# A change to a kernel

A Trainium2 kernel in Tile for eight cores. Each change is traced through the code before it is run; then its result is given, and at the end why.

## The inputs

From the reference program:

~~~python
D_MODEL = 1024
BATCH = 1
SEQ = 256
DEPTH = 2
CHUNK = 64
QBLOCK = 128
HEAD_DIM = 64
N_GROUPS = 4
GROUP_HEADS = D_MODEL // (N_GROUPS * HEAD_DIM)
GROUP_WIDTH = GROUP_HEADS * HEAD_DIM
D_MIX = N_GROUPS * GROUP_WIDTH
IDX_HEADS = 8
IDX_DIM = 32
TOPK_MAX = 256
T5_BUCKETS = 32
T5_MAX_DIST = 128
Q_LORA = 192
KV_LORA = 128
MLA_NOPE = HEAD_DIM
MLA_ROPE = HEAD_DIM // 2
MLA_V = HEAD_DIM
ROPE_THETA = 10000.0
LEFT_CHUNKS = 8
MAX_REL = 256
N_EXPERTS = 64
TOP_K = 8
D_EXPERT = D_MODEL // 4
D_SHARED = D_EXPERT
ROUTED_SCALE = 2.5
ALPHA = (2 * DEPTH) ** 0.25
BETA = (8 * DEPTH) ** -0.25
LN_EPS = 1e-5
RMS_EPS = 1e-6
IN_SIZES = (3 * GROUP_WIDTH, GROUP_HEADS, 3 * GROUP_WIDTH, IDX_HEADS * IDX_DIM, IDX_DIM, IDX_HEADS,
            Q_LORA, KV_LORA, MLA_ROPE, 3 * GROUP_WIDTH)
IN_SPLITS = tuple(int(v) for v in np.cumsum(IN_SIZES)[:-1])
D_IN = sum(IN_SIZES)
kernel_name = 'hybrid_fox_dsa_mla_chunkband_moe_deepnorm'
_drawn_inputs = setup_float32
def setup_float32(seed: int = 0) -> dict:
    key = jax.random.key(0)
    ks = jax.random.split(key, 20)
    def nrm(k, shape, scale):
        return jax.random.normal(k, shape, jnp.float32) * scale
    return {
        'x': nrm(ks[0], (BATCH, SEQ, D_MODEL), 1.0),
        'w_in': nrm(ks[1], (DEPTH, D_MODEL, D_IN), D_MODEL ** -0.5),
        'b_forget': jax.random.uniform(ks[2], (DEPTH, GROUP_HEADS), jnp.float32, 1.0, 4.0),
        'mla_q_norm': 1.0 + nrm(ks[3], (DEPTH, Q_LORA), 0.02),
        'mla_kv_norm': 1.0 + nrm(ks[4], (DEPTH, KV_LORA), 0.02),
        'w_mla_uq': nrm(ks[5], (DEPTH, Q_LORA, GROUP_HEADS * (MLA_NOPE + MLA_ROPE)), Q_LORA ** -0.5),
        'w_mla_ukv': nrm(ks[6], (DEPTH, KV_LORA, GROUP_HEADS * (MLA_NOPE + MLA_V)), KV_LORA ** -0.5),
        't5_rel_bias': nrm(ks[7], (T5_BUCKETS, GROUP_HEADS), 0.5),
        'chunk_rel_bias': nrm(ks[8], (DEPTH, GROUP_HEADS, 2 * MAX_REL + 1), 0.5),
        'w_out': nrm(ks[9], (DEPTH, D_MIX, D_MODEL), BETA * D_MIX ** -0.5),
        'ln1_g': 1.0 + nrm(ks[10], (DEPTH, D_MODEL), 0.02),
        'ln1_b': nrm(ks[11], (DEPTH, D_MODEL), 0.02),
        'w_router': nrm(ks[12], (DEPTH, D_MODEL, N_EXPERTS), D_MODEL ** -0.5),
        'router_bias': nrm(ks[13], (DEPTH, N_EXPERTS), 0.01),
        'w_exp_gu': nrm(ks[14], (DEPTH, N_EXPERTS, D_MODEL, 2 * D_EXPERT), D_MODEL ** -0.5),
        'w_exp_down': nrm(ks[15], (DEPTH, N_EXPERTS, D_EXPERT, D_MODEL), BETA * D_EXPERT ** -0.5),
        'w_sh_gu': nrm(ks[16], (DEPTH, D_MODEL, 2 * D_SHARED), D_MODEL ** -0.5),
        'w_sh_down': nrm(ks[17], (DEPTH, D_SHARED, D_MODEL), BETA * D_SHARED ** -0.5),
        'ln2_g': 1.0 + nrm(ks[18], (DEPTH, D_MODEL), 0.02),
        'ln2_b': nrm(ks[19], (DEPTH, D_MODEL), 0.02),
    }
def setup_float32(seed=0):
    import zlib
    import numpy as np
    out = dict(_drawn_inputs(seed))
    spreads = {}
    factors = {'mla_q_norm': 8.0, 'mla_kv_norm': 8.0}
    for name, (base, spread) in spreads.items():
        noise = np.random.default_rng([zlib.crc32(name.encode()), seed]).standard_normal(out[name].shape)
        drawn = base * np.exp(spread * noise) if base else spread * noise
        out[name] = __import__('jax').numpy.asarray(drawn.astype(out[name].dtype))
    for name, factor in factors.items():
        out[name] = (out[name] * factor).astype(out[name].dtype)
    return out
def setup_inputs():
    return {k: jnp.asarray(v).astype(jnp.bfloat16) for k, v in setup_float32(0).items()}
~~~

## The kernel

This version passes the check below. Parts that the changes do not touch are left out, as marked.

~~~python
import math
import ml_dtypes
import numpy as np
import concourse.bass as bass
from concourse import mybir
BF = mybir.dt.bfloat16
F32 = mybir.dt.float32
F16 = mybir.dt.float16
AF = mybir.ActivationFunctionType
OP = mybir.AluOpType
AX = mybir.AxisListType
CHIP = ("core_a", "core_b", "hbm")
HEAD = ("core_a", "core_b")
GROUPS = [list(range(8))]
NB = ml_dtypes.bfloat16
BIG = -1.0e30
NOSYNC = mybir.DependencyInfo(mybir.DependencyClass.NoSync, mybir.DependencyReason.DATA)
SYNC = mybir.DependencyInfo(mybir.DependencyClass.Sync, mybir.DependencyReason.DATA)
DEPTH = 2
ALPHA = (2 * DEPTH) ** 0.25
LN_EPS = 1e-5
RMS_EPS = 1e-6
CAP = 64
T5_RUNS = (
    [(15, 165), (14, 27), (13, 18), (12, 14), (11, 9), (10, 7), (9, 4), (8, 4)]
    + [(b, 1) for b in range(7, -1, -1)]
    + [(b, 1) for b in range(17, 24)]
    + [(24, 4), (25, 4), (26, 7), (27, 9), (28, 14), (29, 18), (30, 27), (31, 165)]
)
def input_shard_spec():
    return {
        "w_exp_gu": (None, CHIP, None, None),
        "w_exp_down": (None, CHIP, None, None),
        "w_mla_uq": (None, None, HEAD),
        "w_mla_ukv": (None, None, HEAD),
        "chunk_rel_bias": (None, HEAD, None),
        "b_forget": (None, HEAD),
        "t5_rel_bias": (None, HEAD),
    }
def _consts():
    i = np.arange(128)
    eye = np.eye(128)
    anti = eye[::-1]
    k = np.arange(256)
    tri = np.stack([-(128 * st + i[:, None] <= k[None, :]).astype(np.float64) for st in range(2)], 1)
    excl = (i[:, None] < i[None, :]).astype(np.float64)
    iota = np.broadcast_to(np.arange(1, CAP + 1), (128, CAP))
    gsum = (i[:, None] % 32 == i[None, :] % 32) / 1024.0
    g1 = np.zeros((128, 32))
    g3 = np.zeros((128, 2, 32))
    for p in range(128):
        r, t = divmod(p, 16)
        g1[p, 16 * (r % 2) + t] = 1.0
        for h in range(2):
            g3[p, h, 16 * h + t] = 1.0
    cb = np.concatenate([eye, anti, gsum, tri.reshape(128, 512), excl, iota, g1, g3.reshape(128, 64)], 1).astype(np.float16)
    mask = np.zeros((2, 128, 2, 256))
    for half in range(2):
        pos = 128 * half + i
        mask[half, :, 0] = np.where(k[None, :] <= pos[:, None], 0.0, BIG)
        mask[half, :, 1] = np.where(k[None, :] // 64 <= pos[:, None] // 64, 0.0, BIG)
    buckets = np.concatenate([np.full(n, b) for b, n in T5_RUNS])
    hot = np.zeros((2, 32, 384))
# ... lines 64 to 66 left out
    inv = 10000.0 ** (-np.arange(16, dtype=np.float32) / np.float32(16))
    ang = np.arange(256, dtype=np.float32)[:, None] * inv.astype(np.float32)[None, :]
    cos, sin = np.cos(ang).T, np.sin(ang).T
    rope = np.concatenate([cos, cos, -sin, sin], 0)
    f = np.zeros((2, 64, 384), np.float32)
    for half in range(2):
        f[half, :, 0:256] = rope * 1024.0
        f[half, :, 256:384] = rope[:, 128 * half : 128 * half + 128] * 96.0**-0.5
    return eye.astype(NB), cb, mask.reshape(2, 128, 512).astype(NB), hot.astype(NB), f
def kernel(tc, ins, outs):
    nc = tc.nc
# ... lines 78 to 83 left out
    f_d = nc.inline_tensor(f_np, name="cst_f")
    with (
        tc.sbuf_pool(name="cst", bufs=1) as cp,
        tc.sbuf_pool(name="wts", bufs=1) as wp,
        tc.sbuf_pool(name="exp", bufs=8) as ep,
        tc.sbuf_pool(name="per", bufs=1) as rp,
        tc.sbuf_pool(name="tmp", bufs=2) as sp,
        tc.psum_pool(name="ps", bufs=8) as pp,
    ):
        def bank(shape, dtype=F32):
            return pp.tile(shape, dtype, name="bank", tag="bank")
        table = [None, None]
        def load_table(name):
            p = nc.scalar.preload_act_table_set(name).ins
            if table[1] is not None:
                tc.add_manual_dep(p, table[1].name, NOSYNC, reason="table order")
            table[0] = p
        def act(*a, **k):
            i = nc.scalar.activation(*a, **k).ins
            tc.add_manual_dep(i, table[0].name, NOSYNC, reason="table order")
            table[1] = i
        hist = []
        gate = [None]
        def ld(o, i):
            d = nc.sync.dma_start(out=o, in_=i).ins
            size = int(np.prod(o.shape)) * 2
            left = 0
            for prev, sz in reversed(hist[10:]):
                left += sz
                if left > 900_000:
                    tc.add_manual_dep(d, prev.name, SYNC, reason="bounded queue")
                    break
            if gate[0] is not None:
                tc.add_manual_dep(d, gate[0].name, SYNC, reason="after the exchange")
            hist.append((d, size))
        x_in = ins["x"][0]
        xr = rp.tile([128, 2, 1024], BF, name="xr", tag="rA")
        eyeb = cp.tile([128, 128], BF, name="eyeb")
# ... lines 122 to 125 left out
        def scopy(o, i):
            tc.add_manual_dep(nc.scalar.copy(o, i).ins, table[0].name, NOSYNC, reason="table order")
        cb = cp.tile([128, 1184], F16, name="cb")
        eye, anti = cb[:, 0:128], cb[:, 128:256]
        tri = cb[:, 384:896].rearrange("p (s k) -> p s k", s=2)
        excl, iota1 = cb[:, 896:1024], cb[:, 1024:1088]
        g1 = cb[:, 1088:1120]
        g3 = cb[:, 1120:1184].rearrange("p (h m) -> p h m", h=2)
        maskt = cp.tile([128, 2, 256], BF, name="maskt")
        cf = cp.tile([128, 384], F32, name="cf")
        hot = cp.tile([32, 384], BF, name="hot")
        ones = cp.tile([128, 128], F16, name="ones")
        nc.gpsimd.memset(ones[:], 1.0)
        onesf = cp.tile([128, 128], F32, name="onesf")
        nc.gpsimd.memset(onesf[:], 1.0)
        eyef = cp.tile([128, 128], F32, name="eyef")
        gsum = cp.tile([128, 128], F32, name="gsum")
        eyef, gsum = eyef[:], gsum[:]
        def load_win_static(l):
            w = wp.tile([128, 8, 1257], BF, name="win")
            src = ins["w_in"][l].rearrange("(k p) c -> p k c", p=128)
            for dst, col, n in ((0, slice(1540, 1836), 296), (296, slice(1836, 2188), 352)):
                ld(w[:, :, dst : dst + n], src[:, :, col])
            return w
        win = load_win_static(0)
        pid = nc.partition_id()
# ... lines 152 to 156 left out
        def load_win(l, w):
            d = load_small(l)
            b3 = wp.tile([128, 3, 128], BF, name="band3")
# ... lines 160 to 162 left out
            src = ins["w_in"][l].rearrange("(k p) c -> p k c", p=128)
            def hd(base):
                return bass.ds(head * 64 + base, 64)
            pieces = (
                (1000, hd(2188), 64),
# ... lines 168 to 177 left out
            for dst, col, n in pieces:
                ld(w[:, :, dst : dst + n], src[:, :, col])
            return d
        def bcast_rows(t, src_row):
            ld(t, bass.AP(src_row.tensor, src_row.offset, [[256, 4], [0, 32], [1, 256]]))
        def load_small(l):
            d = {}
            uq1 = wp.tile([128, 128], BF, name="uq1")
            uq2 = wp.tile([128, 128], BF, name="uq2")
            ld(uq1[:, 0:96], ins["w_mla_uq"][l, 0:128, :])
            ld(uq2[64:128, 0:96], ins["w_mla_uq"][l, 128:192, :])
            ukv = wp.tile([128, 128], BF, name="ukv")
            ld(ukv[:], ins["w_mla_ukv"][l])
            g = wp.tile([128, 4], BF, name="gains")
# ... lines 192 to 195 left out
            d["raw"] = (uq1, uq2, ukv, g)
            return d
        def load_late(l):
            d = {}
            wo = wp.tile([128, 2, 1024], BF, name="wo")
            for gp in range(2):
                for gg in range(2):
                    ld(wo[64 * gg : 64 * gg + 64, gp, :], ins["w_out"][l, bass.ds(head * 64 + (2 * gp + gg) * 256, 64), :])
            d["wo"] = wo
            d["wr"] = wp.tile([128, 8, 64], BF, name="wr")
            ld(d["wr"][:], ins["w_router"][l].rearrange("(k p) e -> p k e", p=128))
            rb = wp.tile([32, 64], BF, name="rb")
            ld(rb[:], ins["router_bias"][l : l + 1, :].broadcast_to([32, 64]))
            d["rb"] = rb
            for n in ("ln1_g", "ln1_b", "ln2_g", "ln2_b"):
                d[n] = wp.tile([128, 256], BF, name=n, bufs=2)
                bcast_rows(d[n][:], ins[n][l])
            d["sgu"] = ep.tile([128, 8, 512], BF, name="sgu", tag="gu")
            src = ins["w_sh_gu"][l].rearrange("(k p) f -> p k f", p=128)
            for k in range(0, 8, 4):
                ld(d["sgu"][:, k : k + 4, :], src[:, k : k + 4, :])
            d["sdn"] = wp.tile([128, 2, 1024], BF, name="sdn")
            ld(d["sdn"][:], ins["w_sh_down"][l].rearrange("(k p) f -> p k f", p=128))
            return d
        def load_expert(l, e):
            gu = ep.tile([128, 8, 512], BF, name="gu", tag="gu")
            src = ins["w_exp_gu"][l, e].rearrange("(k p) f -> p k f", p=128)
            for k in range(0, 8, 4):
                ld(gu[:, k : k + 4, :], src[:, k : k + 4, :])
            dn = ep.tile([128, 2, 1024], BF, name="dn")
            ld(dn[:], ins["w_exp_down"][l, e].rearrange("(k p) f -> p k f", p=128))
            return gu, dn
        small = load_win(0, win)
        nc.gpsimd.dma_start(out=hot[:], in_=hot_d[bass.ds(half, 1), :, :].rearrange("o p k -> (o p) k"))
        t5c = cp.tile([32, 1], BF, name="t5c")
        nc.gpsimd.dma_start(out=t5c[:], in_=ins["t5_rel_bias"][:, :])
        epsr = cp.tile([128, 2], F32, name="epsr")
        nc.vector.memset(epsr[:, 0:1], RMS_EPS)
        nc.vector.memset(epsr[:, 1:2], LN_EPS)
        nc.gpsimd.tensor_copy(eyef[:], eye)
        nc.gpsimd.tensor_copy(gsum[:], cb[:, 256:384])
        xT0 = rp.tile([128, 8, 256], BF, name="xT0", tag="rB")
        for kt in range(8):
            tp = bank([128, 2, 128], BF)
            for t in range(2):
                nc.tensor.transpose(tp[:, t, :], xr[:, t, 128 * kt : 128 * kt + 128], eyeb[:])
            (nc.vector.tensor_copy if kt % 2 else scopy)(xT0[:, kt, :], tp[:].rearrange("p t q -> p (t q)"))
        xq = rp.tile([128, 8, 128], F16, name="xq")
        nc.vector.tensor_copy(xq[:], xT0[:, :, bass.ds(half * 128, 128)])
        mine = cp.tile([128, 2, 32], BF, name="mine")
# ... lines 246 to 248 left out
        xres = rp.tile([128, 256], F32, name="xres")
        late = load_late(0)
        experts = [load_expert(0, e) for e in range(8)]
        t5b = cp.tile([128, 256], BF, name="t5b")
        def t5_table():
            t5p = bank([1, 384])
            nc.tensor.matmul(t5p[:], lhsT=t5c[:], rhs=hot[:], start=True, stop=True)
            t5r = cp.tile([1, 384], BF, name="t5r")
            nc.scalar.copy(t5r[:], t5p[:])
            v = t5r[0:1, 0:1]
            nc.scalar.dma_start(out=t5b[:], in_=bass.AP(v.tensor, v.offset, [v.ap[0], [1, 128], [1, 256]]))
        def keys0(kt):
            return xT0[:, kt, :]
        def keyhalf0(kt, h):
            return xT0[:, kt, 128 * h : 128 * h + 128]
        keys, keyhalf = keys0, keyhalf0
        def layer_norm(resid, add_ps, g, b, dst):
            y = sp.tile([128, 256], F32, name="lny", bufs=1)
            st = sp.tile([128, 2], F32, name="lnst")
            nc.vector.scalar_tensor_tensor(y[:], resid, ALPHA, add_ps, op0=OP.mult, op1=OP.add, accum_out=st[:, 0:1])
            sq = sp.tile([128, 256], F32, name="lnsq", bufs=1)
            nc.scalar.activation(sq[:], y[:], AF.Square, accum_out=st[:, 1:2])
            mp = bank([128, 2])
            nc.tensor.matmul(mp[:], lhsT=gsum, rhs=st[:], start=True, stop=True)
            ms = sp.tile([128, 2], F32, name="lnms")
            nc.vector.tensor_copy(ms[:], mp[:])
            nv = sp.tile([128, 3], F32, name="lnnv")
            nc.vector.scalar_tensor_tensor(nv[:, 0:1], ms[:, 0:1], ms[:, 0:1], ms[:, 1:2], op0=OP.mult, op1=OP.subtract)
            act(nv[:, 1:2], nv[:, 0:1], AF.Ln, scale=-1.0, bias=epsr[:, 1:2])
            act(nv[:, 2:3], nv[:, 1:2], AF.Exp, scale=-0.5)
            t = sp.tile([128, 256], F32, name="lnt", bufs=1)
            nc.vector.scalar_tensor_tensor(t[:], y[:], ms[:, 0:1], g, op0=OP.subtract, op1=OP.mult)
            nc.vector.scalar_tensor_tensor(dst, t[:], nv[:, 2:3], b, op0=OP.mult, op1=OP.add)
        def transposed(src, hi, lo):
            tp = bank([128, 2, 128])
            for b in range(2):
                nc.tensor.transpose(tp[:, b, :], src[:, 128 * b : 128 * b + 128], eyef)
            nc.scalar.copy(hi[:], tp[:])
            if lo is not None:
                nc.vector.tensor_tensor(lo[:], tp[:], hi[:], OP.subtract)
        for l in range(DEPTH):
            with tc.sbuf_pool(name="attn", bufs=1, reuse_waits="tile") as ap:
                with tc.manual_schedule(engines={mybir.EngineType.PE}):
                    def proj_T(cols, rhs_of, width):
                        p = bank([128, width])
                        for kt in range(8):
                            r = rhs_of(kt)
                            for lo, n, col in cols:
                                o = p[lo : lo + n, :]
                                if len(r.shape) > 2:
                                    o = o.rearrange("p (h r t) -> p h r t", h=2, r=8)
                                nc.tensor.matmul(o, lhsT=win[:, kt, col : col + n], rhs=r, start=kt == 0, stop=kt == 7)
                        return p
                    nc.gpsimd.tensor_copy(win[:, :, 648:664], win[:, :, 632:648])
                    nc.gpsimd.tensor_copy(win[:, :, 664:680], win[:, :, 616:632])
                    uq1b, uq2b, ukvb, graw = small["raw"]
                    gf = wp.tile([128, 4], F32, name="gainsf")
                    nc.gpsimd.tensor_copy(gf[:, 0:1], graw[:, 0:1])
                    nc.gpsimd.tensor_copy(gf[64:128, 1:2], graw[64:128, 1:2])
                    nc.gpsimd.tensor_copy(gf[:, 2:4], graw[:, 2:4])
                    uq1 = wp.tile([128, 128], F32, name="uq1f")
                    uq2 = wp.tile([128, 128], F32, name="uq2f")
                    ukv = wp.tile([128, 128], F32, name="ukvf")
                    for dst, raw, lo in ((uq1, uq1b, 0), (uq2, uq2b, 64)):
                        nc.gpsimd.tensor_copy(dst[lo:128, 0:96], raw[lo:128, 0:96])
# ... lines 314 to 316 left out
                    bandT = ap.tile([128, 2, 128], BF, name="bandT")
# ... lines 318 to 320 left out
                    ikT = ap.tile([128, 256], F32, name="ikT")
                    nc.scalar.copy(ikT[:], pD[:])
                    iqT = ap.tile([128, 2, 128], F32, name="iqT")
# ... lines 324 to 329 left out
                    iw = ap.tile([128, 8], F32, name="iw")
                    nc.vector.tensor_scalar(iw[:], pW[:], 8.0**-0.5 * 32.0**-0.5, None, OP.mult)
                    score = ap.tile([128, 256], F32, name="score")
                    for j in range(4):
# ... lines 334 to 336 left out
                        rl = ap.tile([128, 2, 256], F32, name="relu", bufs=2)
                        nc.scalar.activation(rl[:], pd[:], AF.Relu)
                        for t in range(2):
                            nc.vector.scalar_tensor_tensor(
                                score[:], rl[:, t, :], iw[:, 4 * t + j : 4 * t + j + 1],
                                maskt[:, 1, :] if j + t == 0 else score[:], op0=OP.mult, op1=OP.add,
                            )
                    if l == 0:
                        t5_table()
                    m8 = ap.tile([128, 8], F32, name="m8")
                    for _ in range(8):
                        nc.vector.max(m8[:], score[:])
                        nc.vector.match_replace(score[:], m8[:], score[:], -3.0e38)
                    nc.vector.tensor_scalar(score[:], score[:], -2.0e38, BIG, OP.is_ge, OP.mult)
                    def probs(logits, on_act=True, negmax=None):
                        nm = negmax
                        if nm is None:
                            nm = ap.tile([128, 1], F32, name="nm", bufs=4)
                            nc.vector.tensor_reduce(nm[:], logits, AX.X, OP.max, negate=True)
                        pe = ap.tile([128, 256], F16, name="pexp", bufs=4)
                        sm = ap.tile([128, 1], F32, name="psum_", bufs=4)
                        act(pe[:], logits, AF.Exp, scale=1.0 if negmax is None else -1.0, bias=nm[:], accum_out=sm[:])
                        nc.vector.reciprocal(sm[:], sm[:])
                        if on_act:
                            nc.scalar.activation(pe[:], pe[:], AF.Copy, scale=sm[:])
                        else:
                            nc.vector.tensor_scalar(pe[:], pe[:], sm[:], None, OP.mult)
                        return pe
                    mix = [ap.tile([128, 128], F16, name=f"mix{g}") for g in range(2)]
                    wo = late["wo"]
                    def flip(pe, vec):
                        tp = bank([128, 2, 128], F16)
                        for kt in range(2):
                            nc.tensor.transpose(tp[:, kt, :], pe[:, 128 * kt : 128 * kt + 128], eye)
                        pt = ap.tile([128, 2, 128], F16, name="pT", bufs=4)
                        (nc.vector.tensor_copy if vec else nc.scalar.copy)(pt[:], tp[:])
                        return pt
                    def attend(pt, val, lo, gp, vec):
                        po = bank([128, 128])
                        for kt in range(2):
                            nc.tensor.matmul(po[lo : lo + 64, :], lhsT=val(kt), rhs=pt[:, kt, :], start=kt == 0, stop=kt == 1)
                        (nc.vector.tensor_copy if vec else nc.scalar.copy)(mix[gp][lo : lo + 64, :], po[lo : lo + 64, :])
                    pC = proj_T([(0, 128, 488)], keys, 256)
                    ckvf = ap.tile([128, 256], F32, name="ckvf")
                    nc.scalar.activation(ckvf[:], pC[:], AF.Copy, scale=gf[:, 2:3])
                    skv = ap.tile([128, 256], F32, name="skv")
                    nc.scalar.activation(skv[:], pC[:], AF.Square)
                    pG = proj_T([(0, 128, 296)], own, 128)
                    cqf = ap.tile([128, 2, 128], F32, name="cqf")
                    nc.scalar.activation(cqf[:, 0, :], pG[:], AF.Copy, scale=gf[:, 0:1])
                    sq1 = ap.tile([128, 128], F32, name="sq1")
# ... lines 388 to 390 left out
                    sq2 = ap.tile([128, 128], F32, name="sq2")
                    nc.scalar.activation(sq2[64:128, :], pF[64:128, :], AF.Square)
                    qb = ap.tile([64, 128], F16, name="qb")
# ... lines 394 to 399 left out
                    rkv = ap.tile([128, 256], F32, name="rkv")
                    act(rkv[:], pS[:], AF.Ln, scale=1.0 / 128, bias=epsr[:, 0:1])
                    act(rkv[:], rkv[:], AF.Exp, scale=-0.5)
                    rq = ap.tile([128, 128], F32, name="rq")
                    act(rq[:], pS2[:], AF.Ln, scale=1.0 / 192, bias=epsr[:, 0:1])
                    act(rq[:], rq[:], AF.Exp, scale=-0.5)
                    nc.gpsimd.tensor_tensor(ckvf[:], ckvf[:], rkv[:], OP.mult)
                    nc.gpsimd.tensor_tensor(cqf[:, 0, :], cqf[:, 0, :], rq[:], OP.mult)
                    nc.gpsimd.tensor_tensor(cqf[64:128, 1, :], cqf[64:128, 1, :], rq[64:128, :], OP.mult)
                    pB = proj_T([(0, 64, 936), (64, 64, 616)], keys, 256)
                    kb = ap.tile([64, 256], F16, name="kb")
                    nc.scalar.copy(kb[:], pB[0:64, :])
                    kr = ap.tile([128, 256], F32, name="kr")
                    nc.scalar.copy(kr[64:128, :], pB[64:128, :])
                    km = ap.tile([128, 256], F32, name="km")
                    nc.gpsimd.tensor_tensor(kr[64:128, :], kr[64:128, :], cf[64:128, 0:256], OP.mult)
                    pl_b = bank([128, 256])
                    nc.tensor.matmul(pl_b[:], lhsT=qb[:], rhs=kb[:], start=True, stop=False)
                    for kt in range(2):
                        nc.tensor.matmul(pl_b[:, 128 * kt : 128 * kt + 128], lhsT=bandT[:, 1 - kt, :], rhs=anti, start=False, stop=False)
                    nc.tensor.matmul(pl_b[:], lhsT=eye, rhs=maskt[:, 1, :], start=False, stop=True)
                    pe_b = probs(pl_b[:])
                    zf = ap.tile([128, 2], F32, name="zf")
# ... lines 423 to 427 left out
                    az = ap.tile([128, 2], F32, name="az")
# ... lines 429 to 431 left out
                    lf = ap.tile([128, 2], F32, name="lf")
                    nc.gpsimd.tensor_scalar(zf[:], zf[:], 0.0, None, OP.min)
                    nc.gpsimd.tensor_tensor(lf[:], zf[:], az[:], OP.subtract)
                    lfh = ap.tile([128, 2], BF, name="lfh")
                    nc.gpsimd.tensor_copy(lfh[:], lf[:])
                    lfl = ap.tile([128, 2], BF, name="lfl")
                    nc.gpsimd.tensor_tensor(lfl[:], lf[:], lfh[:], OP.subtract)
                    pA = proj_T([(0, 128, 680)], keys, 256)
                    kfd = ap.tile([128, 256], F16, name="kfd")
                    nc.scalar.copy(kfd[:], pA[:])
                    pE = proj_T([(0, 128, 808)], own, 128)
                    qfd = ap.tile([128, 128], F16, name="qfd")
# ... lines 444 to 457 left out
                    qm = ap.tile([128, 128], F32, name="qm")
                    nc.scalar.activation(qm[0:64, :], pU[0:64, :], AF.Copy, scale=96.0**-0.5)
                    nc.vector.tensor_tensor(qm[64:128, :], pU[64:128, :], cf[64:128, 256:384], OP.mult)
                    pK = bank([128, 256])
                    nc.tensor.matmul(pK[64:128, :], lhsT=gsum[64:128, 0:64], rhs=kr[64:128, :], start=True, stop=True)
# ... lines 463 to 465 left out
                    for st in range(4):
                        k0 = 128 * (st // 2)
                        nc.tensor.matmul(pl_f[:, k0:256], lhsT=(lfl if st % 2 else lfh)[:, st // 2 : st // 2 + 1].broadcast_to([128, 128]), rhs=tri[:, st // 2, k0:256], start=False, stop=False)
                    nc.tensor.matmul(pl_f[:], lhsT=eye, rhs=maskt[:, 0, :], start=False, stop=True)
                    pe_f = probs(pl_f[:])
                    vv = ap.tile([128, 2, 192], F16, name="vv")
                    def values(h):
                        pV = bank([128, 192])
                        for kt in range(8):
                            nc.tensor.matmul(pV[:], lhsT=keyhalf(kt, h), rhs=win[:, kt, 1064:1256], start=kt == 0, stop=kt == 7)
                        nc.scalar.copy(vv[:, h, :], pV[:])
                    values(0)
                    pl_m = bank([128, 256])
                    nc.tensor.matmul(pl_m[:], lhsT=qm[:], rhs=km[:], start=True, stop=False)
                    nc.tensor.matmul(pl_m[:], lhsT=eye, rhs=maskt[:, 1, :], start=False, stop=True)
                    pe_m = probs(pl_m[:])
                    values(1)
                    vm = ap.tile([128, 2, 64], F16, name="vm")
# ... lines 484 to 490 left out
                    nmd = ap.tile([128, 1], F32, name="nmd")
                    nc.vector.tensor_tensor_reduce(score[:], pl_d[:], score[:], -1.0, 3.0e38, OP.add, OP.min, nmd[:])
                    pe_d = probs(score[:], on_act=False, negmax=nmd)
                    pt_b = flip(pe_b, False)
# ... lines 495 to 504 left out
                    ysend = rp.tile([128, 1024], F16, name="ysend", tag="rB")
                    yrecv = rp.tile([128, 1024], F16, name="yrecv", tag="rC")
# ... lines 507 to 509 left out
            if l + 1 < DEPTH:
                small = small_next
            with tc.collective(replica_groups=GROUPS, shared_outs=[yrecv[:]], sems=1) as cc:
                i1 = cc.remote_dma_broadcast_einops(yrecv[:], ysend[:], remote_sem=cc.sems[0], rearrange="R (S t) f -> S (R t) f")
                cc.wait_inc(cc.sems[0], i1, acquire=[yrecv[:]])
# ... lines 515 to 517 left out
            x1 = rp.tile([128, 256], F32, name="x1")
            layer_norm(xres[:], py[:], late["ln1_g"][:], late["ln1_b"][:], x1[:])
            x1b = rp.tile([128, 256], F16, name="x1b", tag="x1b")
            nc.vector.tensor_copy(x1b[:], x1[:])
            x1h = rp.tile([128, 2, 128], F16, name="x1h")
            x1l = rp.tile([128, 2, 128], F16, name="x1l")
# ... lines 524 to 526 left out
            for t in (x1h, x1l):
                for kt in range(8):
                    j, b = divmod(kt, 2)
                    nc.tensor.matmul(pr_[:], lhsT=t[:, b, 32 * j : 32 * j + 32], rhs=late["wr"][:, kt, :], start=n == 0, stop=n == 15)
                    n += 1
            load_table("sigmoid_and_others")
            er = rp.tile([32, 64], F32, name="er")
            act(er[:], pr_[:], AF.Sigmoid)
            sb = rp.tile([32, 64], F32, name="sb")
            nc.vector.tensor_tensor(sb[:], er[:], late["rb"][:], OP.add)
            r8 = rp.tile([32, 8], F32, name="r8")
            nc.vector.max(r8[:], sb[:])
            nc.vector.match_replace(sb[:], r8[:], sb[:], BIG)
            gsm = rp.tile([32, 1], F32, name="gsm")
            gt = rp.tile([32, 64], F32, name="gt")
            nc.vector.scalar_tensor_tensor(gt[:], sb[:], BIG / 2, er[:], op0=OP.is_lt, op1=OP.mult, accum_out=gsm[:])
            nc.vector.reciprocal(gsm[:], gsm[:])
            nc.vector.tensor_scalar(gt[:], gt[:], gsm[:], 2.5, OP.mult, OP.mult)
            xg_all = rp.tile([128, 8, 256], F16, name="xall", tag="rA")
            gall = rp.tile([128, 2, 8], F32, name="gall")
            with tc.collective(replica_groups=GROUPS, shared_outs=[xg_all[:], gall[:]], sems=2) as cc:
                i1 = cc.remote_dma_broadcast_einops(xg_all[:], x1b[:], remote_sem=cc.sems[0], repeat="R (f t) c -> S (R t) f c", sizes={"t": 16})
                i2 = cc.remote_dma_broadcast_einops(gall[:], gt[:], remote_sem=cc.sems[1], rearrange="R (h t) (S e) -> S (R t) h e", sizes={"t": 16})
                cc.wait_inc(cc.sems[0], i1, acquire=[xg_all[:]])
                cc.wait_inc(cc.sems[1], i2, acquire=[gall[:]])
            load_table("silu_and_others")
            psh = bank([128, 4, 32])
            for m in range(4):
                for kt in range(8):
                    j, b = divmod(kt, 2)
                    nc.tensor.matmul(psh[:, m, :], lhsT=late["sgu"][:, kt, 128 * m : 128 * m + 128], rhs=x1h[:, b, 32 * j : 32 * j + 32], start=kt == 0, stop=kt == 7)
            sgs = rp.tile([128, 2, 32], F32, name="sgs")
            act(sgs[:], psh[:, 0:2, :], AF.Silu)
            ash = rp.tile([128, 2, 32], F16, name="ash")
            nc.vector.tensor_tensor(ash[:], psh[:, 2:4, :], sgs[:], OP.mult)
            pz = bank([128, 256])
            for k in range(2):
                for j in range(4):
                    nc.tensor.matmul(pz[32 * j : 32 * j + 32, :], lhsT=ash[:, k, :], rhs=late["sdn"][:, k, 256 * j : 256 * j + 256], start=k == 0, stop=False)
            with tc.sbuf_pool(name="moe", bufs=1, reuse_waits="tile") as ap:
                mk = ap.tile([128, 2, 8], F16, name="mk")
                nc.vector.tensor_scalar(mk[:], gall[:], 0.0, None, OP.is_gt)
                gb = ap.tile([128, 2, 8], F16, name="gb")
                nc.vector.tensor_copy(gb[:], gall[:])
                prk = bank([128, 2, 8])
                nc.tensor.matmul(prk[:, 0, :], lhsT=excl, rhs=mk[:, 0, :], start=True, stop=True)
                nc.tensor.matmul(prk[:, 1, :], lhsT=ones[:], rhs=mk[:, 0, :], start=True, stop=False)
                nc.tensor.matmul(prk[:, 1, :], lhsT=excl, rhs=mk[:, 1, :], start=False, stop=True)
                vr = ap.tile([128, 2, 8], F16, name="vr")
                nc.vector.scalar_tensor_tensor(vr[:], prk[:], 1.0, mk[:], op0=OP.add, op1=OP.mult)
                S = ap.tile([128, 2, 8, CAP], F16, name="S")
                xg = ap.tile([128, 2, 8, 256], F16, name="xg")
                pgs = bank([128, 4, 2])
                ST = ap.tile([128, 4, 2, 128], F16, name="ST")
                gs = ap.tile([128, 4], F32, name="gs")
                for eh in range(2):
                    for h in range(2):
                        nc.vector.tensor_tensor(
                            S[:, h, 4 * eh : 4 * eh + 4, :],
                            iota1.unsqueeze(1).broadcast_to([128, 4, CAP]),
                            vr[:, h, 4 * eh : 4 * eh + 4].unsqueeze(2).broadcast_to([128, 4, CAP]),
                            OP.is_equal,
                        )
                    for k2 in range(4):
                        pg = bank([128, 2, 256])
                        for kk in range(2):
                            kt = 2 * k2 + kk
                            j, b = divmod(kt, 2)
                            for h in range(2):
                                nc.tensor.matmul(
                                    pg[:, kk, :],
                                    lhsT=xg_all[:, 2 * j + h, 128 * b : 128 * b + 128],
                                    rhs=S[:, h, 4 * eh : 4 * eh + 4, :].rearrange("p e s -> p (e s)"),
                                    start=h == 0, stop=h == 1,
                                )
                        (nc.vector.tensor_copy if k2 % 2 else nc.scalar.copy)(xg[:, eh, 2 * k2 : 2 * k2 + 2, :], pg[:])
                    for q in (2 * eh, 2 * eh + 1):
                        ss = lambda h: S[:, h, 2 * q : 2 * q + 2, :].rearrange("p e s -> p (e s)")
                        for h in range(2):
                            nc.tensor.matmul(pgs[:, q, :], lhsT=ss(h), rhs=gb[:, h, 2 * q : 2 * q + 2], start=h == 0, stop=h == 1)
                        tp = bank([128, 2, 128], F16)
                        for h in range(2):
                            nc.tensor.transpose(tp[:, h, :], ss(h), eye)
                        nc.scalar.copy(ST[:, q, :, :], tp[:])
                        for e in range(2):
                            nc.vector.tensor_copy(gs[64 * e : 64 * e + 64, q : q + 1], pgs[64 * e : 64 * e + 64, q, e : e + 1])
                ybs = []
                aTs = [None] * 4
                def gate_up(e):
                    eh, q, ee = e // 4, e // 2, e % 2
                    if ee == 0:
                        aTs[q] = sp.tile([128, 2, 2, CAP], F16, name="aT")
                    gu = experts[e][0]
                    ph = bank([128, 4, CAP])
                    for m in range(4):
                        for kt in range(8):
                            nc.tensor.matmul(
                                ph[:, m, :], lhsT=gu[:, kt, 128 * m : 128 * m + 128],
                                rhs=xg[:, eh, kt, CAP * (e % 4) : CAP * (e % 4) + CAP], start=kt == 0, stop=kt == 7,
                            )
                    sg = sp.tile([128, 2, CAP], F32, name="sg")
                    act(sg[:], ph[:, 0:2, :], AF.Silu)
                    nc.vector.tensor_tensor(aTs[q][:, ee, :, :], ph[:, 2:4, :], sg[:], OP.mult)
                def down(q):
                    yb = ap.tile([128, 1024], F16, name=f"yb{q}")
                    for nn in range(2):
                        py2 = bank([128, 512])
                        for k in range(2):
                            for ee in range(2):
                                nc.tensor.matmul(
                                    py2[64 * ee : 64 * ee + 64, :], lhsT=aTs[q][:, ee, k, :],
                                    rhs=experts[2 * q + ee][1][:, k, 512 * nn : 512 * nn + 512], start=k == 0, stop=k == 1,
                                )
                        if nn:
                            nc.vector.tensor_scalar(yb[:, 512:1024], py2[:], gs[:, q : q + 1], None, OP.mult)
                        else:
                            nc.scalar.activation(yb[:, 0:512], py2[:], AF.Copy, scale=gs[:, q : q + 1])
                    ybs.append(yb)
                with tc.manual_schedule(engines={mybir.EngineType.PE}):
                    for e in range(8):
                        gate_up(e)
                        if e >= 2 and e % 2 == 0:
                            down(e // 2 - 1)
                    down(3)
                load_table("natural_log_exp_and_others")
                part = rp.tile([128, 2, 1024], F16, name="part", tag="rB")
                for h in range(2):
                    for nn in range(2):
                        pc = bank([128, 512])
                        for q in range(4):
                            nc.tensor.matmul(pc[:], lhsT=ST[:, q, h, :], rhs=ybs[q][:, 512 * nn : 512 * nn + 512], start=q == 0, stop=q == 3)
                        (nc.vector.tensor_copy if nn else nc.scalar.copy)(part[:, h, 512 * nn : 512 * nn + 512], pc[:])
            if l + 1 < DEPTH:
                late_next = load_late(l + 1)
                nxt = [load_expert(l + 1, e) for e in range(8)]
            prec = [rp.tile([128, 1024], F16, name=f"precv{h}") for h in range(2)]
            with tc.collective(replica_groups=GROUPS, shared_outs=[p[:] for p in prec], sems=2) as cc:
                incs = [
                    cc.remote_dma_broadcast_einops(prec[h][:], part[:, h, :], remote_sem=cc.sems[h], rearrange="R (S t) f -> S (R t) f")
                    for h in range(2)
                ]
                for h in range(2):
                    cc.wait_inc(cc.sems[h], incs[h], acquire=[prec[h][:]])
            for h in range(2):
                for j in range(4):
                    nc.tensor.matmul(pz[32 * j : 32 * j + 32, :], lhsT=g3[:, h, :], rhs=prec[h][:, 256 * j : 256 * j + 256], start=False, stop=h == 1)
            if l + 1 < DEPTH:
                xres = rp.tile([128, 256], F32, name="xres2", tag="xres")
                layer_norm(x1[:], pz[:], late["ln2_g"][:], late["ln2_b"][:], xres[:])
                xh = rp.tile([128, 2, 128], F16, name="xh")
                transposed(xres, xh, None)
                late = late_next
                experts = nxt
                xev = rp.tile([128, 8, 8, 32], F16, name="xev", tag="rC")
                with tc.collective(replica_groups=GROUPS, shared_outs=[xev[:]], sems=1) as cc:
                    i1 = cc.remote_dma_broadcast_einops(
                        xev[:].rearrange("p r k t -> p r (k t)"), xh[:].rearrange("p b t -> p (b t)"),
# ... lines 684 to 686 left out
                xq = rp.tile([128, 8, 128], F16, name="xq")
                for b in range(2):
# ... lines 689 to 691 left out
                    )
                def keys(kt, xev=xev):
                    return xev[:, :, 4 * (kt % 2) + kt // 2, :].rearrange("p r (h t) -> p h r t", h=2)
                xnat = rp.tile([128, 8, 2, 128], F16, name="xnat", tag="rB")
                for kt in range(8):
                    bj = 4 * (kt % 2) + kt // 2
                    for h in range(2):
                        (nc.gpsimd if h else nc.vector).tensor_copy(
                            xnat[:, kt, h, :].rearrange("p (r t) -> p r t", r=8), xev[:, :, bj, 16 * h : 16 * h + 16]
                        )
                def keyhalf(kt, h, xnat=xnat):
                    return xnat[:, kt, h, :]
            else:
                xo = rp.tile([128, 256], BF, name="xo", tag="x1b")
                layer_norm(x1[:], pz[:], late["ln2_g"][:], late["ln2_b"][:], xo[:])
                oall = rp.tile([128, 8, 256], BF, name="oall", tag="rA")
                with tc.collective(replica_groups=GROUPS, shared_outs=[oall[:]], sems=1) as cc:
                    i1 = cc.remote_dma_broadcast_einops(oall[:], xo[:], remote_sem=cc.sems[0], repeat="R (f t) c -> S (R t) f c", sizes={"t": 16})
                    cc.wait_inc(cc.sems[0], i1, acquire=[oall[:]])
# ... lines 711 to 716 left out
~~~

## The check

Each version is built for the chip and then run in the instruction-level simulator with its race detector on. The run must end, and the outputs must be finite and agree with the reference within bounds. A version can fail by a data race, a semaphore race, a deadlock, NaN or inf, wrong values, a read of memory that it has not written, or a refusal by the build. The simulator fills memory that was never written with NaN and refuses most reads of bytes that still belong to an earlier tile. Tile gives a tile its slot at its first write; tiles of one tag take their slots in the order in which the code first writes them, while other ready work may be reordered; a deadlock over slots is found when the kernel is built.

## Change 1, to the kernel above

~~~diff
--- before.py
+++ after.py
@@ -6,6 +6,7 @@
 BF = mybir.dt.bfloat16
 F32 = mybir.dt.float32
 F16 = mybir.dt.float16
+I32 = mybir.dt.int32
 AF = mybir.ActivationFunctionType
 OP = mybir.AluOpType
 AX = mybir.AxisListType
@@ -21,6 +22,7 @@
 LN_EPS = 1e-5
 RMS_EPS = 1e-6
 CAP = 64
+OVER = (mybir.EngineType.PE, mybir.EngineType.DVE, mybir.EngineType.Activation)
 T5_RUNS = (
     [(15, 165), (14, 27), (13, 18), (12, 14), (11, 9), (10, 7), (9, 4), (8, 4)]
     + [(b, 1) for b in range(7, -1, -1)]
@@ -286,6 +288,67 @@
             nc.scalar.copy(hi[:], tp[:])
             if lo is not None:
                 nc.vector.tensor_tensor(lo[:], tp[:], hi[:], OP.subtract)
+        def overflow(ci, vr, gb, xg_all, experts, part):
+            with tc.sbuf_pool(name="over", bufs=1) as op:
+                W = 256 - CAP
+                obk = [bank([128, 512]) for _ in range(5)]
+                tp = bank([128, 2, 128], F16)
+                turn = [0]
+                def nxt_bank(rows=512):
+                    turn[0] += 1
+                    return obk[turn[0] % 5][:, 0:rows]
+                blocks = ((0, 128), (128, W - 128))
+                iota2 = op.tile([128, W], F16, name="iota2")
+                for i in range(3):
+                    nc.vector.tensor_scalar(iota2[:, CAP * i : CAP * i + CAP], iota1, float(CAP * (i + 1)), None, OP.add)
+                for e in range(8):
+                    cnt = nc.values_load(ci[0:1, e : e + 1], engines=OVER, min_val=0, max_val=256)
+                    gu, dn = experts[e]
+                    with tc.If(cnt > CAP):
+                        S2 = op.tile([128, 2, W], F16, name="S2")
+                        for h in range(2):
+                            nc.vector.tensor_scalar(S2[:, h, :], iota2[:], vr[:, h, e : e + 1], None, OP.is_equal)
+                        xo2 = op.tile([128, 8, W], F16, name="xo2")
+                        for k2 in range(4):
+                            pg = nxt_bank(2 * W).rearrange("p (k w) -> p k w", k=2)
+                            for kk in range(2):
+                                j, b = divmod(2 * k2 + kk, 2)
+                                for h in range(2):
+                                    nc.tensor.matmul(pg[:, kk, :], lhsT=xg_all[:, 2 * j + h, 128 * b : 128 * b + 128], rhs=S2[:, h, :], start=h == 0, stop=h == 1)
+                            nc.vector.tensor_copy(xo2[:, 2 * k2 : 2 * k2 + 2, :], pg)
+                        aT2 = op.tile([128, 2, W], F16, name="aT2")
+                        for k in range(2):
+                            ph = nxt_bank(2 * W).rearrange("p (k w) -> p k w", k=2)
+                            for u in range(2):
+                                m = k + 2 * u
+                                for kt in range(8):
+                                    nc.tensor.matmul(ph[:, u, :], lhsT=gu[:, kt, 128 * m : 128 * m + 128], rhs=xo2[:, kt, :], start=kt == 0, stop=kt == 7)
+                            sg2 = op.tile([128, W], F32, name="sg2", bufs=2)
+                            act(sg2[:], ph[:, 0, :], AF.Silu)
+                            nc.vector.tensor_tensor(aT2[:, k, :], ph[:, 1, :], sg2[:], OP.mult)
+                        yb2 = op.tile([128, 2, 1024], F16, name="yb2")
+                        ST2 = op.tile([128, 2, 2, 128], F16, name="ST2")
+                        gs2 = op.tile([128, 2], F32, name="gs2")
+                        for i, (s0, n) in enumerate(blocks):
+                            pgs2 = nxt_bank(1)
+                            for h in range(2):
+                                nc.tensor.matmul(pgs2[0:n, :], lhsT=S2[:, h, s0 : s0 + n], rhs=gb[:, h, e : e + 1], start=h == 0, stop=h == 1)
+                            nc.vector.tensor_copy(gs2[0:n, i : i + 1], pgs2[0:n, :])
+                            for h in range(2):
+                                nc.tensor.transpose(tp[0:n, h, :], S2[:, h, s0 : s0 + n], eye)
+                            nc.vector.tensor_copy(ST2[0:n, i, :, :], tp[0:n, :, :])
+                            for nn in range(2):
+                                py2 = nxt_bank()
+                                for k in range(2):
+                                    nc.tensor.matmul(py2[0:n, :], lhsT=aT2[:, k, s0 : s0 + n], rhs=dn[:, k, 512 * nn : 512 * nn + 512], start=k == 0, stop=k == 1)
+                                nc.vector.tensor_scalar(yb2[0:n, i, 512 * nn : 512 * nn + 512], py2[0:n, :], gs2[0:n, i : i + 1], None, OP.mult)
+                        for h in range(2):
+                            for nn in range(2):
+                                pc2 = nxt_bank()
+                                for i, (s0, n) in enumerate(blocks):
+                                    nc.tensor.matmul(pc2, lhsT=ST2[0:n, i, h, :], rhs=yb2[0:n, i, 512 * nn : 512 * nn + 512], start=i == 0, stop=i == 1)
+                                o = part[:, h, 512 * nn : 512 * nn + 512]
+                                nc.vector.tensor_tensor(o, o, pc2, OP.add)
         for l in range(DEPTH):
             with tc.sbuf_pool(name="attn", bufs=1, reuse_waits="tile") as ap:
                 with tc.manual_schedule(engines={mybir.EngineType.PE}):
@@ -574,6 +637,13 @@
                 nc.tensor.matmul(prk[:, 1, :], lhsT=excl, rhs=mk[:, 1, :], start=False, stop=True)
                 vr = ap.tile([128, 2, 8], F16, name="vr")
                 nc.vector.scalar_tensor_tensor(vr[:], prk[:], 1.0, mk[:], op0=OP.add, op1=OP.mult)
+                pct = bank([128, 8])
+                for h in range(2):
+                    nc.tensor.matmul(pct[:], lhsT=ones[:], rhs=mk[:, h, :], start=h == 0, stop=h == 1)
+                ci = ap.tile([128, 9], I32, name="ci")
+                nc.vector.tensor_copy(ci[:, 0:8], pct[:])
+                nc.vector.tensor_reduce(ci[:, 8:9], pct[:], AX.X, OP.max)
+                full = nc.values_load(ci[0:1, 8:9], engines=OVER, min_val=0, max_val=256)
                 S = ap.tile([128, 2, 8, CAP], F16, name="S")
                 xg = ap.tile([128, 2, 8, 256], F16, name="xg")
                 pgs = bank([128, 4, 2])
@@ -656,6 +726,8 @@
                         for q in range(4):
                             nc.tensor.matmul(pc[:], lhsT=ST[:, q, h, :], rhs=ybs[q][:, 512 * nn : 512 * nn + 512], start=q == 0, stop=q == 3)
                         (nc.vector.tensor_copy if nn else nc.scalar.copy)(part[:, h, 512 * nn : 512 * nn + 512], pc[:])
+                with tc.If(full > CAP):
+                    overflow(ci, vr, gb, xg_all, experts, part)
             if l + 1 < DEPTH:
                 late_next = load_late(l + 1)
                 nxt = [load_expert(l + 1, e) for e in range(8)]
~~~

### Trace

**1. The diff in order.**
- `I32`: a dtype name. `OVER`: a tuple of TensorE, VectorE and ScalarE.
- `overflow(...)`: a new function. It has an SBUF pool `over` (tags iota2, S2, xo2, aT2, sg2 with two buffers, yb2, ST2, gs2), five fp32 banks and one F16 bank from tag `bank`, eight register loads and eight inner `If` blocks. It updates `part` in place.
- In the moe block: `pct` (one bank), `ci` [128, 9] int32, and a register load `full`.
- After `part` is written: `with tc.If(full > CAP): overflow(...)`, still inside pool `moe`.

**2. The count.** `mk` is 0 or 1, [128, 2, 8]. `pct` is `ones.T @ mk` for h=0 (start) and h=1 (stop): all 128 rows hold the count of tokens for each of eight experts. The group is alone in its own bank, so its start clears no other group's bits. Counts are at most 256, exact in fp32. `nc.vector.tensor_copy(ci[:, 0:8], pct[:])` reads PSUM and writes int32 to SBUF. The reduce writes column 8. All nine columns are written before `ci[0:1, 8:9]` is loaded, and min 0, max 256 bound them.

Is the max into int32 a low-precision accumulation? A maximum selects one of the values, adds nothing, and the output is 4 bytes wide. The builder's test for it is not printed; it stays a small risk.

**3. Names.** `ci, vr, gb, xg_all, experts, part` are all bound before the call; `gb` and `vr` live in `moe`, still open. `eye`, `iota1`, `bank`, `act` are closure names. Inside, the pool is called `op`, which does not clash with the keywords `op0` and `op1` or with `OP`. `experts` still names this layer's list, since `experts = nxt` comes later.

**4. Ranks.** `vr` is (rank+1)·mk, so 1 to 256 or 0. `iota1` is 1 to 64. For i=0 the new tile gets 65..128, for i=1 129..192, for i=2 193..256: columns 0 to 191, all of W=192. F16 holds integers to 256 exactly. The first CAP tokens have ranks 1..64 and stay in the old path, so no token is counted twice and none is missed.

**5. The scalar operand.** `vr[:, h, e : e + 1]` is an F16 pointer scalar for `is_equal`. The Trainium skill's VectorE page states that a [P, 1] scalar is read at its own dtype, any of 1, 2 or 4 bytes, and converted. One such scalar is used, so no dtype pair must match. That makes the operand legal by the chip's rule.

**6. One trip of the inner body, e=0.**
- k2=0: `nxt_bank(384)` is 1536 bytes of one bank. kk=0 runs h=0 start, h=1 stop on columns 0..191; kk=1 then starts on 192..383. The second start clears bits of the whole bank, but the first group has stopped and its data stay.
- kt = 2·k2+kk and `j, b = divmod(kt, 2)` match the old gather's order. k2=3 gives kt 6 and 7. All eight slices of `xo2` are written.
- gate/up: k=0 takes m=0 and m=2, k=1 takes m=1 and m=3. Old code pairs `ph[:, 0:2]` with `ph[:, 2:4]`, the same pairing.
- Blocks (0,128) and (128,64): `pgs2[0:n, :]` is [n,1], copied into `gs2[0:n, i]`; `tp[0:n, h, :]` receives an [n,128] transpose in F16, from an F16 input with F16 `eye`. For n=64 only rows 0..63 of ST2, yb2 and gs2 at i=1 are written, and only those are read (`ST2[0:n, i, h, :]`).
- `pc2` accumulates i=0 with K=128 and i=1 with K=64, then `tensor_tensor(o, o, pc2, OP.add)` has one PSUM input and one SBUF input. Only one tensor input is from PSUM, as the PSUM page requires.

For e=7 the same with `gb[:, h, 7:8]` and `experts[7]`. No slice depends on a count.

**7. Banks.** Could six pinned banks starve the pool of eight? At the call `pz` is open until after the prec collective. `prk`, `pct`, `pgs`, every `pg`, `ph`, `py2` and `pc` have had their last reader earlier in the code. So 1 + 5 + 1 = 7 are held. The remaining slot is free, and `layer_norm`'s `mp` is written after the branch. Turns: pg 4, ph 2, pgs2/py2 6, pc2 4 = 16 per expert; index `turn % 5` stays within 0..4. No wait in the branch needs a later tile.

**8. Expert slots.** Tag `gu` has eight slots and nine tiles per layer: sgu, then e0..e7. e7 waits for the shared matmuls, which run before. The next layer's sgu and gu now wait until the branch has read the old ones. `late_next = load_late(l + 1)` is coded after the branch, and the branch waits for none of those loads. This costs time but forms no cycle.

**9. Tag rA and the exchange.** `xg_all` is read longer. Its next writers are `xall` of layer 1 and `oall`. Tile's tracking covers the local reads, and the senders' data for those exchanges depend on `prec`, which depends on this core's `part` after the branch. Cores may take different branches, but no collective sits inside either `If`.

**10. Activation tables.** `load_table("natural_log_exp_and_others")` precedes the branch, yet `act(sg2[:], ph[:, 0, :], AF.Silu)` is ordered after that load. Does Silu then read the wrong table? The ScalarE page warns that a missing function gives wrong results without a fault, but adds that a compiler pass puts a load before each activation that needs one. The later `Ln` depends equally on that pass. The following `act` calls in `layer_norm` replace `table[1]` before the next `load_table`, so no later table load depends on an instruction inside the branch.

Whether the branch is taken at all: 256·8/64 gives a mean of 32 per expert, and the version without it passes.

**11. Engines in the branch.** The body issues only on TensorE, VectorE and ScalarE; there is no DMA and no GpSimd instruction. `OVER` loads the registers on exactly these three. `full` is loaded well before its use and `cnt` before each inner test. How the builder balances semaphores for a skipped branch is not visible here.

**12. Space.** The new pool adds 384+768+3072+768+1536+4096+1024+a padded 32 = about 11.7 KB, beside moe's about 20.7 KB. The constants, weights (about 37 KB), experts (98,304 bytes), `per` and `tmp` come to roughly 173 KB by the printed lines. About 206,000 of about 212,800 bytes results; this is not exact, but attn is closed by then.

**13. Weighing.** No printed line gives a certain fault. The riskiest new access is the in-place add to `part` in a nested branch with banks first written in a sibling branch; each bank is written by a start matmul in the same branch before it is read, which closes it. Remaining doubts are a builder check (int32 reduce, F16 scalar, Silu order) and slot handling across `If` blocks. The forecast is that it passes.

Verdict before the run: it passes the check (chance of passing: 64 in 100).

### Result

The version passed the check.

## Why change 1 passed

A near version deadlocked:

~~~text
concourse.bass_interp.DeadlockException: Deadlock detected!
Tile bank_1361 (needed by I-1336, BassTileConditionalBlock from kernel.py::724) is waiting for a slot of tag 'bank' (without tag= or offset=, a tile's tag is its name) of pool 'ps' (bufs=8); only 1 of that tag's slots is held (by bank_834), but this control-flow block can't start until as many are free as its body uses.
Tile sgu_2427 (needed by I-2428, InstDMACopy from kernel.py::110) is waiting for a slot of tag 'gu' of pool 'exp' (bufs=8); all of that tag's slots are held by gu_234, gu_239, gu_244, gu_249, gu_254, gu_259, gu_264, gu_269.
[cut]
~~~

From that version to this one:

~~~diff
--- before.py
+++ after.py
@@ -292,4 +292,10 @@
             with tc.sbuf_pool(name="over", bufs=1) as op:
                 W = 256 - CAP
+                obk = [bank([128, 512]) for _ in range(5)]
+                tp = bank([128, 2, 128], F16)
+                turn = [0]
+                def nxt_bank(rows=512):
+                    turn[0] += 1
+                    return obk[turn[0] % 5][:, 0:rows]
                 blocks = ((0, 128), (128, W - 128))
                 iota2 = op.tile([128, W], F16, name="iota2")
@@ -305,13 +311,13 @@
                         xo2 = op.tile([128, 8, W], F16, name="xo2")
                         for k2 in range(4):
-                            pg = bank([128, 2, W])
+                            pg = nxt_bank(2 * W).rearrange("p (k w) -> p k w", k=2)
                             for kk in range(2):
                                 j, b = divmod(2 * k2 + kk, 2)
                                 for h in range(2):
                                     nc.tensor.matmul(pg[:, kk, :], lhsT=xg_all[:, 2 * j + h, 128 * b : 128 * b + 128], rhs=S2[:, h, :], start=h == 0, stop=h == 1)
-                            nc.vector.tensor_copy(xo2[:, 2 * k2 : 2 * k2 + 2, :], pg[:])
+                            nc.vector.tensor_copy(xo2[:, 2 * k2 : 2 * k2 + 2, :], pg)
                         aT2 = op.tile([128, 2, W], F16, name="aT2")
                         for k in range(2):
-                            ph = bank([128, 2, W])
+                            ph = nxt_bank(2 * W).rearrange("p (k w) -> p k w", k=2)
                             for u in range(2):
                                 m = k + 2 * u
@@ -325,14 +331,13 @@
                         gs2 = op.tile([128, 2], F32, name="gs2")
                         for i, (s0, n) in enumerate(blocks):
-                            pgs2 = bank([128, 1])
+                            pgs2 = nxt_bank(1)
                             for h in range(2):
                                 nc.tensor.matmul(pgs2[0:n, :], lhsT=S2[:, h, s0 : s0 + n], rhs=gb[:, h, e : e + 1], start=h == 0, stop=h == 1)
                             nc.vector.tensor_copy(gs2[0:n, i : i + 1], pgs2[0:n, :])
-                            tp = bank([128, 2, 128], F16)
                             for h in range(2):
                                 nc.tensor.transpose(tp[0:n, h, :], S2[:, h, s0 : s0 + n], eye)
                             nc.vector.tensor_copy(ST2[0:n, i, :, :], tp[0:n, :, :])
                             for nn in range(2):
-                                py2 = bank([128, 512])
+                                py2 = nxt_bank()
                                 for k in range(2):
                                     nc.tensor.matmul(py2[0:n, :], lhsT=aT2[:, k, s0 : s0 + n], rhs=dn[:, k, 512 * nn : 512 * nn + 512], start=k == 0, stop=k == 1)
@@ -340,9 +345,9 @@
                         for h in range(2):
                             for nn in range(2):
-                                pc2 = bank([128, 512])
+                                pc2 = nxt_bank()
                                 for i, (s0, n) in enumerate(blocks):
-                                    nc.tensor.matmul(pc2[:], lhsT=ST2[0:n, i, h, :], rhs=yb2[0:n, i, 512 * nn : 512 * nn + 512], start=i == 0, stop=i == 1)
+                                    nc.tensor.matmul(pc2, lhsT=ST2[0:n, i, h, :], rhs=yb2[0:n, i, 512 * nn : 512 * nn + 512], start=i == 0, stop=i == 1)
                                 o = part[:, h, 512 * nn : 512 * nn + 512]
-                                nc.vector.tensor_tensor(o, o, pc2[:], OP.add)
+                                nc.vector.tensor_tensor(o, o, pc2, OP.add)
         for l in range(DEPTH):
             with tc.sbuf_pool(name="attn", bufs=1, reuse_waits="tile") as ap:
~~~

The place that could break most easily is bank demand at `with tc.If(full > CAP):`. The near version's message states the rule: a control-flow block cannot start until as many slots of the tag are free as its body uses. There, only bank_834 was held, so 7 of 8 were free, yet bank_1361 still waited. The body therefore needed all 8.

The differing lines explain this. The near body called `bank(...)` for each use: pg 4, ph 2, pgs2 2, tp 2, py2 4 and pc2 4, which is 18 tiles per expert and 144 over eight. The held bank is likely `pz`, which stays open from the shared matmuls to the `g3` matmuls after the branch. Its release needs `part`, which the block updates, so the eighth slot cannot come free first.

The line that holds is `obk = [bank([128, 512]) for _ in range(5)]`, with one `tp` beside it. `nxt_bank` then hands out slices of those five banks. The body uses 6 banks, 7 are free, and 1 + 6 = 7 is within `bufs=8`.

The gu line in the message follows: `sgu_2427` waits for a slot still held by gu tiles that the blocked body likely reads. Tile's dependencies order the reuse of the five banks.

On a chip. No chip run of this version is shown, and a pass in the simulator leaves that open.

The trace in hindsight. The forecast was right. Step 7 decided it: "1 + 5 + 1 = 7 are held", with `pz` as the open bank, and 4 + 2 + 6 + 4 = 16 turns per expert recounts correctly. It counted ordinary holding and did not have the rule, as the message puts it, that this block can't start until as many slots of tag `bank` are free as its body uses; step 13 left "slot handling across `If` blocks" as a doubt, and the pass settles that for this build. The builder doubts that step 13 lists about the int32 maximum and the F16 scalar are settled by the build too. Step 12 rested on the printed lines. Whether any count exceeded 64, so that the branch body ran, is not printed.

To carry over. When a conditional block in Tile allocates tiles from a shared tag, count the slots that the tiles allocated in its whole body need (at most `bufs`) against those free before it starts, where a slot held by a tile that must outlive the block is not free; a few tiles reused inside the block keep that count small.
